# Output staging and store layout regrouped to eight heads per slot, with the store schedule, slot accounting and final copies adjusted to match

A Trainium2 kernel in Tile, reviewed for correctness before it was run.

## The reference

~~~python
import numpy as np
def setup_inputs():
    batch, n_heads, seq, head_dim = 8, 12, 1024, 64
    return {
        "attn_weights": np.random.randn(batch, n_heads, seq, seq).astype(np.float32),
        "v": np.random.randn(batch, n_heads, seq, head_dim).astype(np.float32),
    }
def reference(attn_weights: np.ndarray, v: np.ndarray) -> np.ndarray:
    return np.einsum('bhqs,bhsd->bhqd', attn_weights, v).astype(np.float32)
import numpy as _np_drawn
_drawn = setup_inputs
def setup_inputs():
    _np_drawn.random.seed(5946337)
    return _drawn()
~~~

## The kernel before

This version passed the check below.

~~~python
from contextlib import ExitStack
import concourse.bass as bass
import concourse.tile as tile
from concourse import bass_utils, mybir
from concourse.bass import ds, ts
from concourse._compat import with_exitstack
@with_exitstack
def kernel_body(
    ctx: ExitStack,
    tc: tile.TileContext,
    attn_weights: bass.AP,
    v: bass.AP,
    out: bass.AP,
):
    nc = tc.nc
    fp32 = mybir.dt.float32
    bf16 = mybir.dt.bfloat16
    PE, DVE, ACT = (getattr(mybir.EngineType, x) for x in ("PE", "DVE", "Activation"))
    B, H, Q, S = attn_weights.shape
    D = v.shape[-1]
    NH = B * H
    P = 128
    VH = 4
    VP = P // VH
    G = Q // VP // 2
    GH = G // 2
    HP = P // 2
    KW = S // (2 * P)
    SB = S // P
    V8 = 2 * VH
    VB = S // (P // V8) // SB
    VR = 32
    NV = NH // VH
    NU = 2 * NV
    HELD_FROM = NV - 8
    BY_SYNC = NV - 4
    NO = 8 + 2
    V_SLOT = 4
    V_AT_ONCE = 4
    V_LOADS = {2: 2, **{q: V_AT_ONCE for q in range(V_AT_ONCE, NV, V_AT_ONCE)}}
    HALVED = NU - 2
    TOGETHER = 8
    BURSTS = {8: ((0, 8),), 16: ((8, 2), (10, 6))}
    ENDS = [2 * q + 2 for q in BURSTS] + [HALVED]
    WHOLE = [n - m for m, n in zip([0] + ENDS, ENDS)]
    def slot(q):
        return q % NO
    attn_q = attn_weights.rearrange("b (hq four) (p r) s -> (b hq) (four p) (r s)", four=VH, p=VP)
    out_q = out.rearrange("b (hq four) (p r) d -> (b hq) (four p) (r d)", four=VH, p=VP)
    out_h = out.rearrange("b h q d -> (b h) q d")
    def out_n(q, fours):
        return out_h[ds(q * VH, fours * VH)].rearrange(
            "(n four) (p r) d -> (four p) n (r d)", four=VH, p=VP
        )
    v_h = v.rearrange("b h q d -> (b h) q d")
    def v_n(q, fours):
        return v_h[ds(q * VH, fours * VH)].rearrange(
            "(n eight) (p r) d -> (eight p) n (r d)", eight=V8, p=P // V8
        )
    def on_dve(g):
        return g % 8 in (0, 2, 4, 5, 7)
    def count_of(g):
        return sum(on_dve(x) == on_dve(g) for x in range(g + 1))
    PER_DVE = sum(on_dve(g) for g in range(G))
    PER_ACT = G - PER_DVE
    sem = tc.alloc_semaphore
    sb = lambda name, shape, dt: nc.alloc_sbuf_tensor(name, shape, dt).ap()
    ident = sb("ident", [P, P], fp32)
    spread = sb("spread", [P, V8, P + VB - 1], bf16)
    abf = [sb(f"abf{i}", [P, G, S], bf16) for i in range(2)]
    at = sb("at", [P, G, KW, P, 2], bf16)
    vr = sb("vr", [P, V_AT_ONCE // 2, VB, SB * D], bf16)
    vbf = sb("vbf", [P, SB, VH, D], bf16)
    ot = sb("ot", [P, GH, P], fp32)
    osb = sb("osb", [P, NO, 2 * G, D], fp32)
    v32 = osb[:, V_SLOT].rearrange("p r d -> p (r d)")
    v_first = v_n(0, 2)[:, 0].rearrange("p (half x) -> p half x", half=2)
    vr_first = vr[:, 0].rearrange("p (half b) x -> p half (b x)", half=2)
    bank = [nc.alloc_psum_tensor(f"bank{i}", [P, 512], fp32).ap() for i in range(8)]
    pt = [b.rearrange("p (k j) -> p k j", k=KW) for b in bank[:4]]
    po = bank[4:6]
    px = bank[6:8]
    s_abf = [sem(f"s_abf{i}") for i in range(2)]
    s_second = {n: sem(f"s_second{n}") for n in range(HALVED, NU)}
    s_v0, s_v, s_cast = sem("s_v0"), sem("s_v"), sem("s_cast")
    s_osb = sem("s_osb")
    s_held, s_end = sem("s_held"), sem("s_end")
    s_t = {True: sem("s_t_dve"), False: sem("s_t_act")}
    s_sp, s_m = sem("s_sp"), sem("s_m")
    s_back = sem("s_back")
    s_cp = [sem(f"s_cp{g}") for g in range(G - 4)]
    s_last, s_ot, s_vbf = sem("s_last"), sem("s_ot"), sem("s_vbf")
    s_out, s_fin = sem("s_out"), sem("s_fin")
    s_const, s_vr = sem("s_const"), sem("s_vr")
    s_half, s_free = sem("s_half"), sem("s_free")
    nc.sync.dma_start(out=v32, in_=v_first[:, 0])
    with tc.tile_critical(sync_engine=mybir.EngineType.Pool, no_gpsimd_drain=True):
        pe = nc.tensor
        def transpose_g(a, g, n):
            if g >= 4:
                pe.wait_ge(s_cp[g - 4], n)
            words = a[:, g].bitcast(fp32).rearrange("p (c k) -> p k c", k=KW)
            for k in range(KW):
                last = pe.matmul(
                    out=pt[g % 4][:, k],
                    lhsT=words[:, k],
                    rhs=ident,
                    is_transpose=True,
                    start=(k == 0),
                    stop=(k == KW - 1),
                )
            last.then_inc(s_t[on_dve(g)])
        def spread_v(n, banks):
            for pair in ((0, 2), (1, 3)):
                for b in range(VB):
                    for h in pair:
                        j = n % 2 * VH + h
                        rows = ds(j * (P // V8) // VR * VR, VR)
                        last = pe.matmul(
                            out=banks[h],
                            lhsT=spread[rows, j, ds(VB - 1 - b, P)],
                            rhs=vr[rows, n // 2, b],
                            start=(b == 0),
                            stop=(b == VB - 1),
                        )
                        if b == VB - 1:
                            last.then_inc(s_sp)
        def transpose_back(parts=((0, 4, px[0]), (4, 4, px[1]))):
            for j0, jn, ps in parts:
                for j in range(jn):
                    last = pe.matmul(
                        out=ps[:, ds(j * P, P)],
                        lhsT=ot[:, j0 + j],
                        rhs=ident,
                        is_transpose=True,
                        start=(j == 0),
                        stop=(j == jn - 1),
                    )
                last.then_inc(s_back)
        def multiply(outs, h, half):
            n = 0
            for kw in range(KW):
                for par in range(2):
                    last = pe.matmul(
                        out=outs,
                        lhsT=vbf[:, 2 * kw + par, h],
                        rhs=at[:, ds(half * GH, GH), kw, ds(h * VP, VP), par],
                        start=(n == 0),
                        stop=(n == SB - 1),
                    )
                    n += 1
            return last
        def pe_unit(i, n, both, loaded, it):
            pe.wait_ge(*loaded)
            for g in range(G):
                if g == GH:
                    pe.wait_ge(s_half, n)
                transpose_g(abf[i], g, n)
            pe.wait_ge(s_ot, both)
            if i == 0:
                pe.wait_ge(s_vr, it)
                which = pe.snap((it - 1) % V_AT_ONCE)
                with pe.If(which > 1):
                    with pe.If(which > 2):
                        spread_v(3, po + px)
                    with pe.Else():
                        spread_v(2, po + px)
                with pe.Else():
                    with pe.If(which > 0):
                        spread_v(1, po + px)
                    with pe.Else():
                        spread_v(0, po + px)
                pe.wait_ge(s_vbf, it * 4)
            transpose_back()
            pe.wait_ge(s_last, both)
            for hp in range(2):
                for h in range(2):
                    for half in range(2):
                        outs = po[hp][ds(half * D, D), ds(h * GH * VP, GH * VP)]
                        last = multiply(outs, 2 * hp + h, half)
                last.then_inc(s_m)
        pe.wait_ge(s_const, 4)
        with nc.Fori(1, NV + 1, 1, engines=(PE,)) as it:
            loaded = pe.snap(it * 16)
            second = pe.snap(it * 2)
            first = pe.snap(second - 1)
            both = pe.snap(it * 4)
            pe_unit(0, first, pe.snap(both - 2), (s_abf[0], loaded), it)
            pe_unit(1, second, both, (s_abf[1], loaded), it)
        pe.wait_ge(s_ot, 2 * (NU + 1))
        transpose_back()
        def engine(dve):
            eng = nc.vector if dve else nc.scalar
            copy = nc.vector.tensor_copy if dve else nc.scalar.copy
            per = PER_DVE if dve else PER_ACT
            e = 0 if dve else 1
            def spread_copy(h, ps, count):
                eng.wait_ge(s_sp, count)
                copy(
                    out=vbf[:, :, h], in_=ps.rearrange("p (k d) -> p k d", k=SB)
                ).then_inc(s_vbf)
            def back_copy(rows, j0, jn, ps, count):
                eng.wait_ge(s_back, count)
                return copy(
                    out=rows.rearrange("p (half j) d -> p j half d", half=2)[:, ds(j0, jn)],
                    in_=ps[:, ds(0, jn * P)].rearrange("p (j half d) -> p j half d", half=2, d=D),
                )
            def rows_of(n):
                return osb[:, slot(n // 2), ds(n % 2 * G, G)]
            def back_copies(rows, count, free=None):
                if free is not None:
                    eng.wait_ge(s_free, free)
                for k in range(2):
                    last = back_copy(rows, 4 * k, 4, px[k], count + k + 1)
                last.then_inc(s_out)
            def copy_g(g, count):
                eng.wait_ge(s_t[dve], count)
                ins = copy(
                    out=at[:, g].rearrange("c k j two -> c (k j two)"),
                    in_=bank[g % 4].bitcast(bf16),
                )
                if g < G - 4:
                    ins.then_inc(s_cp[g])
                elif g == (G - 1 if dve else G - 2):
                    ins.then_inc(s_last)
            def product(count):
                eng.wait_ge(s_m, count)
                copy(
                    out=ot.rearrange("c j (h p) -> c h j p", h=VH)[:, ds(2 * e, 2)],
                    in_=po[e].rearrange("c (h j p) -> c h j p", h=2, j=GH),
                ).then_inc(s_ot)
            mine = [g for g in range(G) if on_dve(g) == dve]
            def unit(n, base, rows, free):
                of_t, of_sp, of_back, of_m = base
                for g in mine:
                    copy_g(g, of_t + (n * per + count_of(g)))
                if n % 2 == 0:
                    spread_copy(e, po[e], of_sp + (2 * n + 2 * e + 2))
                    spread_copy(2 + e, px[e], of_sp + (2 * n + 2 * e + 2))
                if not dve:
                    back_copies(rows, of_back + 2 * n, free)
                product(of_m + (2 * n + e + 1))
            un = 4
            with nc.Fori(1, NU // un + 1, 1, engines=(DVE if dve else ACT,)) as it:
                base = [eng.snap(it * (un * k) - un * k) for k in (per, 2, 2, 2)]
                if dve:
                    for n in range(un):
                        unit(n, base, None, None)
                else:
                    first = eng.snap((it * 2 - 2) % NO)
                    second = eng.snap((it * 2 - 1) % NO)
                    before = eng.snap((it * 2 + (NO - 3)) % NO)
                    free = eng.snap(it + 0)
                    for n, q in enumerate((before, first, first, second)):
                        rows = osb[:, ds(q, 1), ds((n - 1) % 2 * G, G)].rearrange(
                            "p one r d -> p (one r) d"
                        )
                        unit(n, base, rows, free if n == 1 else None)
            k = 1 - e
            back_copy(rows_of(NU - 1), 4 * k, 4, px[k], 2 * NU + k + 1).then_inc(s_fin)
        nc.vector.memset(ident, 0.0).then_inc(s_const)
        nc.vector.memset(spread, 0.0).then_inc(s_const)
        for h in range(2):
            nc.vector.memset(ot[:, :, ds(h * HP, HP)], 0.0).then_inc(s_ot)
        for half in range(2):
            part = ds(half * (SB * D * VB // 4), SB * D * VB // 4)
            last = nc.vector.tensor_copy(out=vr_first[:, 0, part], in_=v32[:, part])
        last.then_inc(s_cast)
        engine(True)
        engine(False)
        nc.scalar.wait_ge(s_held, 16 * (BY_SYNC - HELD_FROM) // 2)
        pool = nc.gpsimd
        def load_attn(n):
            pieces = [(0, G)] if n < HALVED else [(0, GH), (GH, GH)]
            for g0, gn in pieces:
                pool.dma_start(
                    out=abf[n % 2][:, ds(g0, gn)].rearrange("p g s -> p (g s)"),
                    in_=attn_q[n // 2][:, ds((n % 2 * G + g0) * S, gn * S)],
                ).then_inc(s_abf[n % 2] if g0 == 0 else s_second[n], 16)
        def load_v(q, fours):
            pool.dma_start(
                out=vr[:, ds(q % V_AT_ONCE // 2, fours // 2)].rearrange("p n b x -> p n (b x)"),
                in_=v_n(q, fours),
            ).then_inc(s_v, 16)
        def store(q, fours, eng, done):
            eng.wait_ge(s_out, 2 * (q + fours) + 1)
            at_slot = osb[:, ds(slot(q), fours)].rearrange("p n r d -> p n (r d)")
            eng.dma_start(
                out=out_n(q, fours), in_=at_slot,
                **({"single_packet": True} if eng is pool and fours == 2 else {}),
            ).then_inc(done, 16)
        def store_2(q):
            store(q, 2, pool, s_held)
        load_attn(0)
        pool.dma_start(out=vr_first[:, 1], in_=v_first[:, 1]).then_inc(s_v0, 16)
        load_attn(1)
        tc.wait_critical_data_deps()
        pool.wait_ge(s_const, 2)
        pool.affine_select(
            out=ident,
            in_=ident,
            compare_op=mybir.AluOpType.not_equal,
            fill=1.0,
            base=0,
            pattern=[[-1, P]],
            channel_multiplier=1,
        ).then_inc(s_const)
        pool.wait_ge(s_const, 3)
        pool.affine_select(
            out=spread,
            in_=spread,
            compare_op=mybir.AluOpType.not_equal,
            fill=1.0,
            base=VB - 1,
            pattern=[[-P, V8], [-1, P + VB - 1]],
            channel_multiplier=VB,
        ).then_inc(s_const)
        for n in range(NU - 2):
            q, i = n // 2, n % 2
            if i == 0 and q + 1 in V_LOADS:
                pool.wait_ge(s_sp, 4 * (q + 1))
                load_v(q + 1, V_LOADS[q + 1])
            pool.wait_ge(s_t[True], (n + 1) * PER_DVE)
            load_attn(n + 2)
            if i == 0 and q % TOGETHER == 0 and 0 < q <= HELD_FROM:
                for q0, fours in BURSTS[q]:
                    store(q0, fours, pool, s_osb)
        for q in range(HELD_FROM, BY_SYNC, 2):
            store_2(q)
        pool.drain()
        nc.sync.sem_inc(s_free, NO // 2)
        nc.sync.sem_inc(s_half, WHOLE[0])
        nc.sync.wait_ge(s_cast, 1)
        nc.sync.wait_ge(s_v0, 16)
        nc.sync.sem_inc(s_vr, 2)
        for k in range(1, NV // 2):
            stored = 2 * (k - 1)
            if stored in BURSTS:
                done = list(BURSTS).index(stored)
                nc.sync.wait_ge(s_osb, 16 * sum(len(BURSTS[x]) for x in BURSTS if x <= stored))
                nc.sync.sem_inc(s_free, TOGETHER // 2)
                nc.sync.sem_inc(s_half, WHOLE[done + 1])
            if 2 * k in V_LOADS:
                nc.sync.wait_ge(s_v, 16 * (1 + list(V_LOADS).index(2 * k)))
                nc.sync.sem_inc(s_vr, V_LOADS[2 * k])
        for n in range(HALVED, NU):
            nc.sync.wait_ge(s_second[n], 16)
            nc.sync.sem_inc(s_half)
        nc.sync.wait_ge(s_osb, 16 * sum(len(x) for x in BURSTS.values()))
        store(NV - 4, 2, nc.sync, s_end)
        store(NV - 2, 1, nc.sync, s_end)
        nc.sync.wait_ge(s_fin, 2)
        nc.sync.wait_ge(s_out, NU)
        nc.sync.dma_start(
            out=out_q[NV - 1], in_=osb[:, slot(NV - 1)].rearrange("p r d -> p (r d)")
        ).then_inc(s_end, 16)
        landed = nc.scalar.alloc_register("landed")
        nc.scalar.reg_mov(landed, 16 * 3)
    tc.keep_in_program_order(nc.scalar.wait_ge(s_end, nc.scalar.snap(landed)))
    tc.keep_in_program_order(nc.scalar.sem_inc(s_end, 1))
_INS = ['attn_weights', 'v']
_OUTS = [((8, 12, 1024, 64), 'float32')]
def kernel(**inputs):
    import numpy as _np
    import concourse.bacc as _bacc
    import concourse.tile as _tile
    from concourse import mybir as _mybir
    from concourse.bass_utils import run_bass_kernel_spmd as _run
    nc = _bacc.Bacc("TRN2", target_bir_lowering=False, num_devices=1)
    arrays, args = {}, []
    for name in _INS:
        a = _np.ascontiguousarray(inputs[name])
        if a.dtype.kind in "iu":
            a = a.astype(_np.int64)
        arrays[f"in_{name}_dram"] = a
        args.append(nc.dram_tensor(f"in_{name}_dram", a.shape, _mybir.dt.from_np(a.dtype), kind="ExternalInput").ap())
    for i, (shape, dtype) in enumerate(_OUTS):
        dt = _mybir.dt.from_np(_np.dtype(dtype))
        args.append(nc.dram_tensor(f"out_{i}_dram", shape, dt, kind="ExternalOutput").ap())
    with _tile.TileContext(nc) as tc:
        kernel_body(tc, *args)
    r = _run(nc, [arrays], core_ids=[0])
    got = tuple(r.results[0][f"out_{i}_dram"] for i in range(len(_OUTS)))
    return got[0]
~~~

## The change

The output staging buffer now holds five slots of eight heads each, so that each partition of a store carries 64 consecutive query rows (16 KiB) instead of 32. The product copy splits the query index `p` into a pair bit and sixteen groups. The copy back from PSUM then places each pair bit's rows in the right half of a 64-row run, on 64 partitions per group of four heads. The second burst of stores is shortened to six groups, one more pair is held to the end, and the last two groups leave in a single store.

~~~diff
--- before.py
+++ after.py
@@ -31,27 +31,26 @@
     VB = S // (P // V8) // SB
     VR = 32
     NV = NH // VH
     NU = 2 * NV
-    HELD_FROM = NV - 8
+    HELD_FROM = NV - 10
     BY_SYNC = NV - 4
     NO = 8 + 2
     V_SLOT = 4
     V_AT_ONCE = 4
     V_LOADS = {2: 2, **{q: V_AT_ONCE for q in range(V_AT_ONCE, NV, V_AT_ONCE)}}
     HALVED = NU - 2
     TOGETHER = 8
-    BURSTS = {8: ((0, 8),), 16: ((8, 2), (10, 6))}
+    BURSTS = {8: ((0, 8),), 16: ((8, 2), (10, 4))}
     ENDS = [2 * q + 2 for q in BURSTS] + [HALVED]
     WHOLE = [n - m for m, n in zip([0] + ENDS, ENDS)]
     def slot(q):
-        return q % NO
+        return q % NO // 2
     attn_q = attn_weights.rearrange("b (hq four) (p r) s -> (b hq) (four p) (r s)", four=VH, p=VP)
-    out_q = out.rearrange("b (hq four) (p r) d -> (b hq) (four p) (r d)", four=VH, p=VP)
     out_h = out.rearrange("b h q d -> (b h) q d")
     def out_n(q, fours):
         return out_h[ds(q * VH, fours * VH)].rearrange(
-            "(n four) (p r) d -> (four p) n (r d)", four=VH, p=VP
+            "(n eight) (p r) d -> (eight p) n (r d)", eight=V8, p=P // V8
         )
     v_h = v.rearrange("b h q d -> (b h) q d")
     def v_n(q, fours):
         return v_h[ds(q * VH, fours * VH)].rearrange(
@@ -71,10 +70,10 @@
     at = sb("at", [P, G, KW, P, 2], bf16)
     vr = sb("vr", [P, V_AT_ONCE // 2, VB, SB * D], bf16)
     vbf = sb("vbf", [P, SB, VH, D], bf16)
     ot = sb("ot", [P, GH, P], fp32)
-    osb = sb("osb", [P, NO, 2 * G, D], fp32)
-    v32 = osb[:, V_SLOT].rearrange("p r d -> p (r d)")
+    osb = sb("osb", [P, NO // 2, 4 * G, D], fp32)
+    v32 = osb[:, V_SLOT // 2, ds(0, 2 * G)].rearrange("p r d -> p (r d)")
     v_first = v_n(0, 2)[:, 0].rearrange("p (half x) -> p half x", half=2)
     vr_first = vr[:, 0].rearrange("p (half b) x -> p half (b x)", half=2)
     bank = [nc.alloc_psum_tensor(f"bank{i}", [P, 512], fp32).ap() for i in range(8)]
     pt = [b.rearrange("p (k j) -> p k j", k=KW) for b in bank[:4]]
@@ -124,18 +123,18 @@
                             stop=(b == VB - 1),
                         )
                         if b == VB - 1:
                             last.then_inc(s_sp)
-        def transpose_back(parts=((0, 4, px[0]), (4, 4, px[1]))):
-            for j0, jn, ps in parts:
-                for j in range(jn):
+        def transpose_back():
+            for j0 in range(0, GH, 4):
+                for j in range(4):
                     last = pe.matmul(
-                        out=ps[:, ds(j * P, P)],
+                        out=px[j0 // 4][:, ds(j * P, P)],
                         lhsT=ot[:, j0 + j],
                         rhs=ident,
                         is_transpose=True,
                         start=(j == 0),
-                        stop=(j == jn - 1),
+                        stop=(j == 3),
                     )
                 last.then_inc(s_back)
         def multiply(outs, h, half):
             n = 0
@@ -198,21 +197,25 @@
                 eng.wait_ge(s_sp, count)
                 copy(
                     out=vbf[:, :, h], in_=ps.rearrange("p (k d) -> p k d", k=SB)
                 ).then_inc(s_vbf)
-            def back_copy(rows, j0, jn, ps, count):
+            def back_copy(rows, n, k, count):
                 eng.wait_ge(s_back, count)
-                return copy(
-                    out=rows.rearrange("p (half j) d -> p j half d", half=2)[:, ds(j0, jn)],
-                    in_=ps[:, ds(0, jn * P)].rearrange("p (j half d) -> p j half d", half=2, d=D),
-                )
-            def rows_of(n):
-                return osb[:, slot(n // 2), ds(n % 2 * G, G)]
-            def back_copies(rows, count, free=None):
+                for pp in range(2):
+                    last = copy(
+                        out=rows[ds(n // 2 % 2 * HP, HP), ds(pp * 2 * G + n % 2 * G, G)].rearrange(
+                            "p (half j) d -> p j half d", half=2
+                        )[:, ds(4 * k, 4)],
+                        in_=px[k][ds(pp * HP, HP)].rearrange(
+                            "p (j half d) -> p j half d", half=2, d=D
+                        ),
+                    )
+                return last
+            def back_copies(rows, n, count, free=None):
                 if free is not None:
                     eng.wait_ge(s_free, free)
                 for k in range(2):
-                    last = back_copy(rows, 4 * k, 4, px[k], count + k + 1)
+                    last = back_copy(rows, n, k, count + k + 1)
                 last.then_inc(s_out)
             def copy_g(g, count):
                 eng.wait_ge(s_t[dve], count)
                 ins = copy(
@@ -225,10 +228,10 @@
                     ins.then_inc(s_last)
             def product(count):
                 eng.wait_ge(s_m, count)
                 copy(
-                    out=ot.rearrange("c j (h p) -> c h j p", h=VH)[:, ds(2 * e, 2)],
-                    in_=po[e].rearrange("c (h j p) -> c h j p", h=2, j=GH),
+                    out=ot.rearrange("c j (pp h p) -> c h j pp p", pp=2, h=VH)[:, ds(2 * e, 2)],
+                    in_=po[e].rearrange("c (h j p pp) -> c h j pp p", h=2, j=GH, pp=2),
                 ).then_inc(s_ot)
             mine = [g for g in range(G) if on_dve(g) == dve]
             def unit(n, base, rows, free):
                 of_t, of_sp, of_back, of_m = base
@@ -237,28 +240,25 @@
                 if n % 2 == 0:
                     spread_copy(e, po[e], of_sp + (2 * n + 2 * e + 2))
                     spread_copy(2 + e, px[e], of_sp + (2 * n + 2 * e + 2))
                 if not dve:
-                    back_copies(rows, of_back + 2 * n, free)
+                    back_copies(rows, (n - 1) % un, of_back + 2 * n, free)
                 product(of_m + (2 * n + e + 1))
             un = 4
             with nc.Fori(1, NU // un + 1, 1, engines=(DVE if dve else ACT,)) as it:
                 base = [eng.snap(it * (un * k) - un * k) for k in (per, 2, 2, 2)]
                 if dve:
                     for n in range(un):
                         unit(n, base, None, None)
                 else:
-                    first = eng.snap((it * 2 - 2) % NO)
-                    second = eng.snap((it * 2 - 1) % NO)
-                    before = eng.snap((it * 2 + (NO - 3)) % NO)
+                    now = eng.snap((it - 1) % (NO // 2))
+                    before = eng.snap((it + (NO // 2 - 2)) % (NO // 2))
                     free = eng.snap(it + 0)
-                    for n, q in enumerate((before, first, first, second)):
-                        rows = osb[:, ds(q, 1), ds((n - 1) % 2 * G, G)].rearrange(
-                            "p one r d -> p (one r) d"
-                        )
+                    for n, q in enumerate((before, now, now, now)):
+                        rows = osb[:, ds(q, 1)].rearrange("p one r d -> p (one r) d")
                         unit(n, base, rows, free if n == 1 else None)
             k = 1 - e
-            back_copy(rows_of(NU - 1), 4 * k, 4, px[k], 2 * NU + k + 1).then_inc(s_fin)
+            back_copy(osb[:, slot(NV - 1)], NU - 1, k, 2 * NU + k + 1).then_inc(s_fin)
         nc.vector.memset(ident, 0.0).then_inc(s_const)
         nc.vector.memset(spread, 0.0).then_inc(s_const)
         for h in range(2):
             nc.vector.memset(ot[:, :, ds(h * HP, HP)], 0.0).then_inc(s_ot)
@@ -281,11 +281,11 @@
             pool.dma_start(
                 out=vr[:, ds(q % V_AT_ONCE // 2, fours // 2)].rearrange("p n b x -> p n (b x)"),
                 in_=v_n(q, fours),
             ).then_inc(s_v, 16)
-        def store(q, fours, eng, done):
-            eng.wait_ge(s_out, 2 * (q + fours) + 1)
-            at_slot = osb[:, ds(slot(q), fours)].rearrange("p n r d -> p n (r d)")
+        def store(q, fours, eng, done, ready=None):
+            eng.wait_ge(s_out, ready or 2 * (q + fours) + 1)
+            at_slot = osb[:, ds(slot(q), fours // 2)].rearrange("p n r d -> p n (r d)")
             eng.dma_start(
                 out=out_n(q, fours), in_=at_slot,
                 **({"single_packet": True} if eng is pool and fours == 2 else {}),
             ).then_inc(done, 16)
@@ -337,9 +337,9 @@
             stored = 2 * (k - 1)
             if stored in BURSTS:
                 done = list(BURSTS).index(stored)
                 nc.sync.wait_ge(s_osb, 16 * sum(len(BURSTS[x]) for x in BURSTS if x <= stored))
-                nc.sync.sem_inc(s_free, TOGETHER // 2)
+                nc.sync.sem_inc(s_free, sum(fours for _, fours in BURSTS[stored]) // 2)
                 nc.sync.sem_inc(s_half, WHOLE[done + 1])
             if 2 * k in V_LOADS:
                 nc.sync.wait_ge(s_v, 16 * (1 + list(V_LOADS).index(2 * k)))
                 nc.sync.sem_inc(s_vr, V_LOADS[2 * k])
@@ -347,16 +347,12 @@
             nc.sync.wait_ge(s_second[n], 16)
             nc.sync.sem_inc(s_half)
         nc.sync.wait_ge(s_osb, 16 * sum(len(x) for x in BURSTS.values()))
         store(NV - 4, 2, nc.sync, s_end)
-        store(NV - 2, 1, nc.sync, s_end)
         nc.sync.wait_ge(s_fin, 2)
-        nc.sync.wait_ge(s_out, NU)
-        nc.sync.dma_start(
-            out=out_q[NV - 1], in_=osb[:, slot(NV - 1)].rearrange("p r d -> p (r d)")
-        ).then_inc(s_end, 16)
+        store(NV - 2, 2, nc.sync, s_end, NU)
         landed = nc.scalar.alloc_register("landed")
-        nc.scalar.reg_mov(landed, 16 * 3)
+        nc.scalar.reg_mov(landed, 16 * 2)
     tc.keep_in_program_order(nc.scalar.wait_ge(s_end, nc.scalar.snap(landed)))
     tc.keep_in_program_order(nc.scalar.sem_inc(s_end, 1))
 _INS = ['attn_weights', 'v']
 _OUTS = [((8, 12, 1024, 64), 'float32')]
~~~

## The check

The check is the build for the chip, then a run in the instruction-level simulator with its race detector on. The run must end, and the outputs must be finite and agree with the reference within bounds. The ways it can end:

A. it passes
B. a data race: two accesses to the same memory (SBUF, PSUM or DRAM) that nothing orders, a PSUM bank conflict among them
C. a semaphore race: a wait that different increments can meet, or an increment or clear that is not ordered with a wait and can change what the wait sees
D. deadlock or hang: instructions wait on each other for ever, whether the build finds the cycle, the simulator stops, or the run times out
E. NaN or inf turns up in an output or on the way
F. wrong values: finite, but they differ from the reference by more than the check allows
G. a read of memory that was never written or still holds another tile's data, or an access out of bounds
H. the build refuses the kernel: no space, an operand or instruction that the hardware rules do not allow, or a check of the builder such as low-precision accumulation
I. the chip stops the program with an error

## The review, before the run

**Layout.** `attn_q` gives query row = 32p + 16(n%2) + g. The new `out_n` gives row = 64p' + r', so p' = p//2 and r' = 32(p%2) + 16(n%2) + g.
- `product` reads `"c (h j p pp) -> c h j pp p"` and writes `ot` columns as `(pp h p)`. After `transpose_back`, partition pp·64 + 16h + p' of `px[k]` holds that row.
- `back_copy` takes `px[k][ds(pp * HP, HP)]` into rows `pp * 2 * G + n % 2 * G`, on partitions `n // 2 % 2 * HP`. This agrees with the store.
- The half/j order (g = 8·half + j) matches `multiply`. The arithmetic is unchanged.

**Slots.** `slot(q) = q % NO // 2` gives 0 to 4. ACT uses `now = (it-1) % 5` and `before = (it-2) % 5`, with unit index `(n - 1) % un`, so each trip fills one slot.
- The zero result that trip 1 copies back goes to slot 4.
- `v32` now sits in slot 2, which ACT first writes in trip 3, long after the cast.
- The final copies use slot(23) = 1. DVE and ACT take different `k`, hence different rows.

**PSUM and `ot`.** DVE owns `po[0]` and `ot` columns pp·64+0..31. ACT owns `po[1]` and columns pp·64+32..63. PE is held by `s_ot` and `s_last` as before. No new bank conflict appears.

**Operand shapes.** The product copy now has four free dimensions, [2, 8, 2, 16], where it had three. The Trainium skill's SBUF page describes operands as a 4-D tensor layout beside the partition, so this should encode. The ScalarE copy is the less certain of the two. 64-partition copies starting at 0 or 64 look fine.

**`s_free` as planned.** It starts at 5. Burst 8 stores slots 0–3 and adds 4, giving 9. Burst 16 stores q = 8..13 (slots 4, 0, 1) and adds 3, giving 12. Twelve trips need 12, and the freed slots are the right ones. `s_held` needs 16·6//2 = 48, and `store_2` runs for q = 14, 16, 18, giving 48. `s_end` needs 32 from two stores.

**Is burst 16 issued?** This place deserves the least trust. The Pool loop still reads `if i == 0 and q % TOGETHER == 0 and 0 < q <= HELD_FROM:`. With NV = 24, `HELD_FROM` was 16 and is now 14.
- q = 8 satisfies the condition.
- q = 16 does not, because 16 <= 14 is false. No other q up to 22 is a multiple of 8.
- The two stores `(8, 2), (10, 4)` are therefore never emitted. `s_osb` receives 16 in total.

SP still iterates over `BURSTS`. At k = 9, `stored` = 16, and `nc.sync.wait_ge(s_osb, 16 * sum(...))` asks for 16·(1+2) = 48. Nothing else increments `s_osb`, so SP stops there and never issues the later `s_free`, `s_half` and `s_vr` increments.

The rest follows:
- `s_half` = WHOLE[0] + WHOLE[1] = 18 + 16 = 34. PE in unit 34 reaches `pe.wait_ge(s_half, n)` at g = 8 with n = 35 and waits.
- By then `s_t[True]` = 34·10 + 5 = 345. Pool at n = 34 waits for 350, so it never reaches the held stores.
- DVE and ACT wait for transposes of unit 34.
- Even past that, ACT trip 10 would need `s_free` >= 10, and it is 9.

Every engine waits and no increment is pending. If the run could end, q = 8..13 would also be missing from the output, but it cannot end.

**Earlier failures.** Up to unit 34 the slot reuse by trips 6–9 is covered by the burst-8 wait on `s_osb`. No race, unwritten read or bad value is seen before the stall.

Chances: A 2%, B 3%, C 1%, D 84%, E 1%, F 2%, G 1%, H 5%, I 1%.

Forecast: D

## The result

The version deadlocked.

~~~text
DeadlockException: Deadlock detected!
simulate(): machine quiescent with 7 timeline(s) still parked — deadlock:
  core 0 I-1051: parked on SemWait { wait: SyncWait { sync_type: semaphore, id: 107, ant_name: Some("s_osb"), wait_mode: sem_ge_imm, wait_value: Some(48), wait_reg: None }, receive_overhead_ns: 0 }
  core 0 I-108: parked on SemWait { wait: SyncWait { sync_type: semaphore, id: 134, ant_name: Some("s_half"), wait_mode: sem_ge_reg, wait_value: None, wait_reg: Some("PE_tmp_85") }, receive_overhead_ns: 12 }
  core 0 I-667: parked on SemWait { wait: SyncWait { sync_type: semaphore, id: 110, ant_name: Some("s_t_dve"), wait_mode: sem_ge_reg, wait_value: None, wait_reg: Some("DVE_tmp_664") }, receive_overhead_ns: 7 }
  core 0 I-669: parked on DeviceAcquire { device: Engine { engine: DVE, component: WAIT_STAGE }, role: OTHER, parts: DeviceParts { mask: 65535, mode: 0 } }
  core 0 I-842: parked on SemWait { wait: SyncWait { sync_type: semaphore, id: 111, ant_name: Some("s_t_act"), wait_mode: sem_ge_reg, wait_value: None, wait_reg: Some("Activation_tmp_839") }, receive_overhead_ns: 8 }
  core 0 I-844: parked on DeviceAcquire { device: Engine { engine: Activation, component: WAIT_STAGE }, role: OTHER, parts: DeviceParts { mask: 65535, mode: 0 } }
  core 0 I-998: parked on SemWait { wait: SyncWait { sync_type: semaphore, id: 110, ant_name: Some("s_t_dve"), wait_mode: sem_ge_imm, wait_value: Some(350), wait_reg: None }, receive_overhead_ns: 8 }
  The program has branches, so an instruction said to be still to come may never run.
  Core 0: SP is stuck at I-1051 (EventSemaphore): s_osb (Sem107) is 16 and must be >= 48. Everything found on this core that adds to it has run; PL I-958 (DMACopy, kernel.py:288) is the last in program order.
  Core 0: ACT is stuck at I-842 (TensorCopy, kernel.py:221): s_t_act (Sem111) is 207 and must be >= 208. PE I-74 (Matmult, kernel.py:103) adds 1 on each pass of its loop, and PE is stuck in that loop at I-108; 11 more instructions would add to it.
  Core 0: DVE is stuck at I-667 (TensorCopy, kernel.py:221): s_t_dve (Sem110) is 345 and must be >= 346. PE I-70 (Matmult, kernel.py:103) adds 1 on each pass of its loop, and PE is stuck in that loop at I-108; 19 more instructions would add to it.
  Core 0: PL is stuck at I-998 (DMACopy, kernel.py:276): s_t_dve (Sem110) is 345 and must be >= 350. PE I-70 (Matmult, kernel.py:103) adds 1 on each pass of its loop, and PE is stuck in that loop at I-108; 19 more instructions would add to it.
[cut]
~~~

## The repair

A later version passed the same check. Against the failing version:

~~~diff
--- before.py
+++ after.py
@@ -39,7 +39,6 @@
     V_AT_ONCE = 4
     V_LOADS = {2: 2, **{q: V_AT_ONCE for q in range(V_AT_ONCE, NV, V_AT_ONCE)}}
     HALVED = NU - 2
-    TOGETHER = 8
     BURSTS = {8: ((0, 8),), 16: ((8, 2), (10, 4))}
     ENDS = [2 * q + 2 for q in BURSTS] + [HALVED]
     WHOLE = [n - m for m, n in zip([0] + ENDS, ENDS)]
@@ -322,7 +321,7 @@
                 load_v(q + 1, V_LOADS[q + 1])
             pool.wait_ge(s_t[True], (n + 1) * PER_DVE)
             load_attn(n + 2)
-            if i == 0 and q % TOGETHER == 0 and 0 < q <= HELD_FROM:
+            if i == 0 and q in BURSTS:
                 for q0, fours in BURSTS[q]:
                     store(q0, fours, pool, s_osb)
         for q in range(HELD_FROM, BY_SYNC, 2):
~~~

## Which parts matter

Each of these was run through the same check:

- only the part of the repair at lines 325 to 325 (from `if i == 0 and q % TOGETHER == 0 and 0 < q <= HELD_FROM:`) of the failing version: passed the check

## Why

The change moves `HELD_FROM = NV - 8` to `HELD_FROM = NV - 10`, so with NV = 24 it falls from 16 to 14. That matches the shorter second burst: `BURSTS = {8: ((0, 8),), 16: ((8, 2), (10, 4))}` covers q = 0 to 13, and the held stores begin at 14.

`HELD_FROM` had another use that was not adjusted to the new value. The Pool loop decides whether to write a burst with `if i == 0 and q % TOGETHER == 0 and 0 < q <= HELD_FROM:`. Before the change q = 16 passed as 16 <= 16; now 16 <= 14 is false. Only q = 8 passes, so the two stores of burst 16 are never emitted.

SP still counts them. In its loop over k, the test is `if stored in BURSTS:`. At k = 9, `stored` is 16 and the wait asks for 16 · (1 + 2) = 48. Burst 8 has one store, so `s_osb` is 16. The tool says the same: "s_osb (Sem107) is 16 and must be >= 48. Everything found on this core that adds to it has run".

In code order:
- On SP, the `s_osb` wait at k = 9 stands before `nc.sync.sem_inc(s_half, WHOLE[done + 1])` of that same k.
- On PE, `pe.wait_ge(s_half, n)` stands at g = 8 of each unit. ENDS is [18, 34, 46] and WHOLE is [18, 16, 12], so SP had given 18 + 16 = 34. Unit 34, counted from 0, is the first unit of loop trip 18 and asks for 35. PE waits for SP there.
- DVE has seen 34 · 10 + 5 = 345 of its transposes and ACT 34 · 6 + 3 = 207. They wait for 346 and 208, which the second half of unit 34 would supply.
- On Pool, burst 16 would have stood at n = 32. Pool has passed that place and waits at n = 34 for 35 · 10 = 350.

The root is not a cycle. SP waits for stores that do not exist in the program, and everything else is held up behind SP. If Pool could go on, its later stores raise `s_held`, not `s_osb`.

The repair replaces the guard by `if i == 0 and q in BURSTS:`. Both sides now ask the same table. At n = 32 Pool issues two stores, `s_osb` reaches 48, and SP gives the rest. The run with only this line changed passed, and that decides the matter. It is a cure: the missing stores are issued and the output agrees with the reference, so the wait was not merely relaxed.

Deleting `TOGETHER = 8` has nothing to do with the fault; in the failing version the guard was its only use. The regrouped slots, the product copy and the 64-partition copies are unchanged by the repair and are not at fault.

The printed part of the report does not give the value of `s_half`. The 34 and 35 are counted from the code, and the transpose counts 345 and 207 agree with them.

## On a chip

Yes: SP's wait for 48 could never be met on a chip either, because the program holds only one DMA that raises `s_osb`, so the kernel would hang. This rests on the code and on the Trainium skill's page "Debugging Trainium Hangs", which names unsatisfiable semaphore waits as a cause of kernel hangs and describes an execution timeout as how they surface; no chip run is shown.

## The review in hindsight

The review was right in both letter and cause. The deciding step came after the planned counts of `s_free`, `s_held` and `s_end` had balanced: it asked "Is burst 16 issued?" and put numbers into the guard, "q = 16 does not, because 16 <= 14 is false."

Balancing the waits against `BURSTS` alone would have shown nothing, since that table is consistent with every SP count. Testing whether the producer's condition lets each entry through exposed the gap.

Its forecast of the stopping point matches the report wherever the report prints a value that the review gave: 48 wanted on `s_osb` with 16 there, 345 DVE transposes, and Pool waiting for 350. It doubted the ScalarE copy with four free dimensions, but that copy passed in the repaired version. No real flaw affects the conclusion.

## What to carry to other kernels

When a constant changes, look up every use of it: here one bound both started the held stores and limited which bursts were issued. Where one engine waits on counts taken from a table and another issues the work under a separate condition, put each table entry through that condition with numbers. Making both sides test the same table, as the passing repair does, removes this source of disagreement; that each side's loop reaches every entry of the table still has to be checked. A wait whose increments were never emitted needs no cycle to stop every engine behind it.
